# A change to a kernel

A Trainium2 kernel in Tile for eight cores. Each change is traced through the code before it is run; then its result is given, and at the end why.

## The inputs

From the reference program:

~~~python
D_MODEL = 1024
BATCH = 1
SEQ = 512
DEPTH = 2
GRID_W = 64
CTX_LEN = 256
HEAD_DIM = 64
GQA_Q_HEADS = 8
GQA_KV_HEADS = 2
GQA_GROUP = GQA_Q_HEADS // GQA_KV_HEADS
DIFF_HEADS = 4
DIFF_V_DIM = 2 * HEAD_DIM
CONV_CH = 512
CONV_WIDTH = 31
D_FF = -(-8 * D_MODEL // (3 * 256)) * 256
Q_BLOCK = 128
ROPE_THETA = 10000.0
EPS = 1e-6
ATTN_SCALE = HEAD_DIM ** -0.5
GQA_Q_W = GQA_Q_HEADS * HEAD_DIM
GQA_KV_W = GQA_KV_HEADS * HEAD_DIM
DIFF_QK_W = DIFF_HEADS * 2 * HEAD_DIM
DIFF_V_W = DIFF_HEADS * DIFF_V_DIM
CONV_IN_W = 2 * CONV_CH
IN_WIDTHS = (GQA_Q_W, GQA_KV_W, GQA_KV_W, DIFF_QK_W, DIFF_QK_W, DIFF_V_W, CONV_IN_W)
D_IN = sum(IN_WIDTHS)
IN_OFFSETS = tuple(int(v) for v in np.cumsum(IN_WIDTHS)[:-1])
N_BRANCH = 3
kernel_name = "hybrid_gqa_diffattn_conformer_prefix_dit"
~~~

The reference program's inputs, by name, type and shape, before any split over the cores:

~~~text
x: bfloat16 [1, 512, 1024]
c: bfloat16 [1, 1024]
ctx: bfloat16 [1, 256, 1024]
c_ctx: bfloat16 [1024]
w_mod: bfloat16 [2, 1024, 6144]
b_mod: bfloat16 [2, 6144]
g_norm1: bfloat16 [2, 1024]
w_in: bfloat16 [2, 1024, 3328]
w_gate: bfloat16 [2, 1024, 3072]
b_gate: bfloat16 [2, 3072]
g_q_gqa: bfloat16 [2, 64]
g_k_gqa: bfloat16 [2, 64]
g_q_diff: bfloat16 [2, 64]
g_k_diff: bfloat16 [2, 64]
lambda_q1: bfloat16 [2, 64]
lambda_k1: bfloat16 [2, 64]
lambda_q2: bfloat16 [2, 64]
lambda_k2: bfloat16 [2, 64]
g_subln: bfloat16 [2, 128]
w_dw: bfloat16 [2, 31, 512]
b_dw: bfloat16 [2, 512]
g_conv_ln: bfloat16 [2, 512]
b_conv_ln: bfloat16 [2, 512]
w_a: bfloat16 [2, 512, 1024]
w_b: bfloat16 [2, 512, 1024]
w_c: bfloat16 [2, 512, 1024]
w_out: bfloat16 [2, 1024, 1024]
g_norm2: bfloat16 [2, 1024]
w_ffn_in: bfloat16 [2, 1024, 5632]
w_ffn_out: bfloat16 [2, 2816, 1024]
~~~

## The kernel

This version passes the check below. Parts that the changes do not touch are left out, as marked.

~~~python
import math
import ml_dtypes
import numpy as np
from concourse import bass, mybir
AF = mybir.ActivationFunctionType
ALU = mybir.AluOpType
AX = mybir.AxisListType
BF = mybir.dt.bfloat16
F32 = mybir.dt.float32
I32 = mybir.dt.int32
FR = mybir.dt.float32r
G8 = [list(range(8))]
W8 = ("core_a", "core_b", "hbm")
EPS = 1e-6
D = 1024
NT = 768
CT = 256
FF = 2816
FS = 352
def input_shard_spec():
    return {
        "x": (None, None, W8),
# ... lines 23 to 35 left out
def _rope_table():
    t = np.arange(512)
    row, col = (t // 64).astype(np.float32), (t % 64).astype(np.float32)
    inv = (10000.0 ** (-np.arange(16, dtype=np.float32) / 16)).astype(np.float32)
    ang = np.stack([row[:, None] * inv, col[:, None] * inv], axis=1)
    c, s = np.cos(ang), np.sin(ang)
    cc = np.stack([c, c], axis=2).reshape(512, 64)
    ss = np.stack([-s, s], axis=2).reshape(512, 64)
    return np.concatenate([cc, ss], axis=1).astype(np.float32)
def kernel(tc, ins, outs):
    Kernel(tc, ins, outs).run()
class Kernel:
    def __init__(self, tc, ins, outs):
        self.tc, self.nc, self.ins, self.out = tc, tc.nc, ins, outs[0]
        self.cm = None
        self.recent = []
    def open_block(self, name, sems, bufs, skip=0):
        if self.cm is not None:
            self.cm.__exit__(None, None, None)
        self.r = {k: pool.tile(shape, dt, name=f"r_{name}_{k}", **kw) for k, (pool, shape, dt, kw) in bufs.items()}
        self.cm = self.tc.collective(
            replica_groups=G8, shared_outs=[t[:] for t in self.r.values()], sems=sems + skip, stream=name
        )
        self.cc = self.cm.__enter__()
        self.free = list(self.cc.sems)[skip:]
    def close_block(self):
        self.cm.__exit__(None, None, None)
        self.cm = None
    def send(self, *transfers):
        sem = self.free.pop(0)
        tot = 0
        for dst, src, pat, sizes in transfers:
            tot += self.cc.remote_dma_broadcast_einops(dst, src, remote_sem=sem, repeat=pat, sizes=sizes)
        self.cc.wait_inc(sem, tot, acquire=[t[0] for t in transfers])
    def load(self, out, in_, pace=None):
        nc = self.nc
        if pace is not None:
            if len(self.recent) >= pace:
                nc.sync.keepalive_nop([nc.sync.lower_ap(self.recent[-pace])])
            self.recent.append(out)
        nc.sync.dma_start(out=out, in_=in_)
    def fence(self, ap):
        self.nc.sync.keepalive_nop([self.nc.sync.lower_ap(ap)])
    def psA(self):
        return self.pA.tile([128, 2, 512], F32, name="psA", tag="A")
    def psS(self):
        return self.pS.tile([128, 512], F32, name="psS", tag="S")
    def psT(self):
        return self.pS.tile([128, 1024], BF, name="psT", tag="S")
    def warm(self, n):
        ps = self.psS()
        for _ in range(n):
            self.nc.tensor.matmul(ps[:], lhsT=self.idb[:], rhs=self.wsrc[:], start=True, stop=True)
    def rsqrt(self, v, n, eps):
        y = self.sb.tile([128, n], F32, name="rs_y", tag=f"rs_y{n}", bufs=3)
        x = self.sb.tile([128, n], F32, name="rs_x", tag=f"rs_x{n}", bufs=3)
        self.nc.gpsimd.tensor_scalar(out=x[:], in0=v, scalar1=eps, scalar2=None, op0=ALU.add)
        self.nc.gpsimd.tensor_tensor(out=y[:], in0=x[:], in1=self.mhalf[:, 0:n], op=ALU.pow)
        return y
    def run(self):
        tc = self.tc
# ... lines 97 to 101 left out
        ):
            with tc.sbuf_pool(name="p0", bufs=1) as self.ph:
                self.setup()
                self.open_b0()
                for c in range(3):
                    self.norm_a(0, c, f"sr{c}")
                list(self.mods(0, [0, 1]))
                self.weights0()
                self.stagger(self.norm_b(0, 0, c, f"sr{c}", f"hT{c}") for c in range(3))
                self.warm(10)
                self.setup2()
                self.project(0)
            with tc.sbuf_pool(name="p1", bufs=1, reuse_waits="tile") as self.ph:
                self.recent = []
                self.weights2(0)
                self.tab1 = self.tables(1)
                next(self.tab1)
                self.weights3(0)
                self.wmod(0, [2, 3, 4, 5])
                self.weights1()
                self.wmod(1, [0, 1, 2])
                self.attention(0)
                self.ffn_phase(0)
                self.project(1)
                self.attention(1)
                self.ffn_phase(1)
    def open_b0(self):
        sb = self.sb
        b = {f"sr{c}": (sb, [128, 8, 2], F32, {"tag": f"sr{c}"}) for c in range(3)}
        b.update({f"hT{c}": (self.ph, [128, 8, CT], FR, {}) for c in range(3)})
        self.open_block("b0", 6, b, skip=40)
    def open_attn(self, l):
        sb = self.sb
        lat = l == 1
        chunks = (1, 2) if lat else (0, 1, 2)
        b = {}
        if not lat:
            b["csr0"] = (sb, [128, 8, 4], F32, {"tag": "csr0"})
        b["csr1"] = (sb, [128, 8, 8], F32, {"tag": "csr1"})
        for c in chunks:
            b[f"og{c}"] = (sb, [128, 4, CT], BF, {"tag": f"og{c}"})
            b[f"od{c}"] = (sb, [128, 8, 128], BF, {"tag": f"od{c}"})
            b[f"oc{c}"] = (sb, [128, 4, CT], BF, {"tag": f"oc{c}"})
        self.open_block(f"at{l}", (len(chunks) * 3 + (1 if lat else 2)), b)
    def open_ffn(self, l):
        sb, ph = self.sb, self.ph
        chunks = (1, 2) if l else (0, 1, 2)
        b = {}
        for c in chunks:
            b[f"m{c}"] = (ph, [128, 8, CT], BF, {"tag": f"hT{c}_0"})
            b[f"sr{c}"] = (sb, [128, 8, 2], F32, {"tag": f"sr{c}"})
            b[f"h{c}"] = (ph, [128, 8, CT], BF, {"tag": f"hT{c}_1"})
        for c in chunks[:2]:
            b[f"f{c}"] = (ph, [128, 8, 2, CT], BF, {"tag": "hr", "bufs": 2})
            b[f"fb{c}"] = (ph, [128, 6, CT], BF, {"tag": "hrb", "bufs": 2})
        n = len(chunks) * 3 + 2
        if l:
            b["x1"] = (ph, [128, 8, 2, 128], BF, {"tag": "hT0_0"})
# ... lines 160 to 162 left out
    def open_next(self):
        sb, ph = self.sb, self.ph
        b = {"f2": (ph, [128, 8, 2, CT], BF, {"tag": "hr", "bufs": 2}), "fb2": (ph, [128, 6, CT], BF, {"tag": "hrb", "bufs": 2})}
        for c in range(3):
            b[f"sr{c}"] = (sb, [128, 8, 2], F32, {"tag": f"sr{c}"})
            b[f"hT{c}"] = (ph, [128, 8, CT], BF, {"tag": f"hT{c}_0"})
        self.open_block("nx", 7, b)
    def setup(self):
        nc, sb, ins = self.nc, self.sb, self.ins
        pid = self.spid = nc.sync.partition_id()
        self.par = nc.tensor.partition_id() % 2
        self.apar = nc.scalar.partition_id() % 2
        load = self.load
# ... lines 176 to 178 left out
        W = self.W = [{}, {}]
        self.idb = sb.tile([128, 128], BF, name="idb")
        load(self.idb[:], idb_d[:, :])
        xin = self.ph.tile([128, 6, 128], BF, name="xin")
        load(xin[:, 0:2, :], ins["ctx"][0].rearrange("(b p) f -> p b f", p=128))
        load(xin[:, 2:6, :], ins["x"][0].rearrange("(b p) f -> p b f", p=128))
        cin = self.ph.tile([16, 128], BF, name="cin")
        load(cin[0:8, :], ins["c"][0].rearrange("(k p) -> k p", p=128))
        load(cin[8:16, :], ins["c_ctx"].rearrange("(k p) -> k p", p=128))
        vrow = self.ph.tile([16, 128], BF, name="vrow")
        load(vrow[0:12, :], ins["b_mod"].rearrange("l (q n) -> (l q) n", q=6)[:, bass.ds(pid * 128, 128)])
        load(vrow[12:14, :], ins["g_norm1"][:, :])
        load(vrow[14:16, :], ins["g_norm2"][:, :])
        self.idf = sb.tile([128, 128], F32, name="idf")
        load(self.idf[:], idf_d[:, :])
        self.wmod(0, [0, 1])
        self.onesb = sb.tile([128, 1], BF, name="onesb")
        nc.vector.memset(self.onesb[:], 1.0)
        onesf = self.ph.tile([128, 192], F32, name="onesf0")
        nc.gpsimd.memset(onesf[:], 0.0)
        nc.gpsimd.memset(onesf[:, 64:192], 1.0)
        self.onesr = sb.tile([128, 128], FR, name="onesr")
        nc.vector.tensor_copy(self.onesr[:], onesf[:, 64:192])
        self.half = sb.tile([128, 2, 128], FR, name="half")
# ... lines 203 to 206 left out
        self.mhalf = sb.tile([128, 10], F32, name="mhalf")
        nc.gpsimd.memset(self.mhalf[:], -0.5)
        self.wsrc = sb.tile([128, 512], BF, name="wsrc")
        nc.vector.memset(self.wsrc[:], 0.0)
        self.mask2 = sb.tile([128, 2], F32, name="mask2")
# ... lines 212 to 214 left out
        csil = self.ph.tile([16, 2, 128], BF, name="csil")
        cth = self.ph.tile([16, 128], F32, name="cth")
        nc.scalar.activation(out=cth[:], in_=cin[:], func=AF.Tanh, scale=0.5)
        nc.vector.scalar_tensor_tensor(out=cth[:], in0=cth[:], scalar=1.0, in1=cin[:], op0=ALU.add, op1=ALU.mult)
        nc.vector.tensor_scalar_mul(out=cth[:], in0=cth[:], scalar1=0.5)
        nc.vector.tensor_copy(csil[:, 0], cth[:])
        nc.vector.tensor_tensor(out=csil[:, 1], in0=cth[:], in1=csil[:, 0], op=ALU.subtract)
        self.cT = sb.tile([128, 8, 4], BF, name="cT")
# ... lines 223 to 231 left out
        self.vec = sb.tile([128, 90], F32, name="vec")
        nc.vector.tensor_copy(self.vec[:, 0:16], pv[:, 0:16])
        self.xf = sb.tile([128, NT], F32, name="xf")
# ... lines 235 to 239 left out
        self.mod = [sb.tile([128, 6, 2], F32, name=f"mod{l}") for l in range(2)]
        self.aa = [sb.tile([128, 2, 2], F32, name=f"aa{l}") for l in range(2)]
        self.gtm = [sb.tile([128, 2, 2], F32, name=f"gtm{l}") for l in range(2)]
    def setup2(self):
        nc, sb, ins = self.nc, self.sb, self.ins
        pid = self.spid
        load = self.load
        tab = self.tables(0)
        next(tab)
        vrow2 = self.ph.tile([6, 128], BF, name="vrow2")
        load(vrow2[0:6, :], ins["b_gate"].rearrange("l (q n) -> (l q) n", q=3)[:, bass.ds(pid * 128, 128)])
        vrow3 = self.ph.tile([68, 2, 64], BF, name="vrow3")
# ... lines 252 to 255 left out
        gsub = self.ph.tile([128, 2, 128], BF, name="gsub")
        load(gsub[:], ins["g_subln"][:, :].partition_broadcast(128))
        lamt = self.ph.tile([128, 4, 2, 64], BF, name="lamt")
# ... lines 259 to 262 left out
        self.tab0 = tab
        self.idr = sb.tile([128, 128], FR, name="idr")
        nc.vector.tensor_copy(self.idr[:], self.idf[:])
        self.k0 = sb.tile([64, NT], FR, name="k0")
        self.q0 = sb.tile([64, NT], FR, name="q0")
        self.kd = sb.tile([128, NT], FR, name="kd")
        self.qd = sb.tile([128, 384], FR, name="qd")
        self.vg = sb.tile([128, 6, 64], BF, name="vg")
        self.vd = sb.tile([128, 6, 128], BF, name="vd")
        self.ul = sb.tile([128, 512 + 30], BF, name="ul")
        self.uc = sb.tile([128, 256 + 30], BF, name="uc")
# ... lines 274 to 277 left out
    def _setup3(self, vrow2, vrow3, gsub, lamt):
        nc, sb = self.nc, self.sb
# ... lines 280 to 284 left out
        wh = sb.tile([128, 62], F32, name="wh")
        nc.vector.tensor_scalar_mul(out=wh[:], in0=self.vec[:, 28:90], scalar1=0.5)
        id2 = sb.tile([128, 64], F32, name="id2")
        nc.vector.tensor_tensor(out=id2[:], in0=self.idf[:, 0:64], in1=self.idf[:, 64:128], op=ALU.add)
        self.wh, self.id2 = wh, id2
        self.hb = sb.tile([128, 6], F32, name="hb")
        nc.vector.tensor_scalar_mul(out=self.hb[:], in0=self.vec[:, 16:22], scalar1=0.5)
        self.lnh = sb.tile([128, 4], F32, name="lnh")
# ... lines 293 to 295 left out
        for l in range(2):
            lam_init = 0.8 - 0.6 * math.exp(-0.3 * l)
            gsl = sb.tile([128, 128], F32, name=f"gsl{l}")
            nc.vector.tensor_scalar_mul(out=gsl[:], in0=gsub[:, l, :], scalar1=1.0 - lam_init)
            self.gsubs.append(gsl)
            lp = self.ph.tile([128, 2, 64], F32, name=f"lp{l}")
            ld = self.ph.tile([128, 2], F32, name=f"ld{l}")
# ... lines 303 to 306 left out
            nl = sb.tile([128, 1], F32, name=f"nl{l}")
# ... lines 308 to 311 left out
        self.wd = [self.build_wd(0)]
    def wmod(self, l, qs):
        W = self.W[l].setdefault("mod", {})
        src = self.ins["w_mod"][l].rearrange("(k p) (q n) -> q p k n", p=128, q=6)
        for q in qs:
            W[q] = self.ph.tile([128, 8, 128], BF, name=f"wmod{l}_{q}", tag="wst", bufs=4 if l == 0 and q < 2 else 3)
            self.load(W[q][:], src[q][:, :, bass.ds(self.spid * 128, 128)], pace=3)
# ... lines 319 to 332 left out
    def gate_cols(self, l):
        wg = self.ins["w_gate"][l].rearrange("(k p) (q n) -> q p k n", p=128, q=3)
        return [wg[q][:, :, bass.ds(self.spid * 128, 128)] for q in range(3)]
    def weights0(self):
        nc, w, ph = self.nc, self.W[0], self.ph
        w["qkv"] = ph.tile([128, 8, 448], FR, name="wqkv0")
        w["dq"] = ph.tile([128, 8, 128], FR, name="wdq0")
        w["cv"] = ph.tile([128, 8, 128], FR, name="wcv0")
        w["g"] = ph.tile([128, 3, 8, 128], FR, name="wg0")
        c = self.win_cols(0)
        def stage(dst, *srcs):
            st = ph.tile([128, 8, 128], BF, name="wst", tag="wst", bufs=4)
            o = 0
            for s in srcs:
                n = s.shape[-1]
                self.load(st[:, :, o : o + n], s, pace=3)
                o += n
            return lambda: nc.scalar.copy(dst, st[:, :, 0:o])
# ... lines 351 to 359 left out
    def weights1(self):
        w, ph = self.W[1], self.ph
        w["qkv"] = ph.tile([128, 8, 448], BF, name="wqkv1")
        w["dq"] = ph.tile([128, 8, 128], BF, name="wdq1")
        w["cv"] = ph.tile([128, 8, 128], BF, name="wcv1")
        w["g"] = ph.tile([128, 3, 8, 128], BF, name="wg1")
# ... lines 366 to 376 left out
    def weights2(self, l):
        w, ins = self.W[l], self.ins
        for nm in ("w_a", "w_b", "w_c"):
            t = w[nm] = self.ph.tile([128, 4, 128], BF, name=f"{nm}{l}", tag=nm)
            if nm == "w_b":
                self.load(t[:], ins[nm][l].rearrange("(h p) n -> p h n", p=128), pace=3)
            else:
                src = ins[nm][l].rearrange("(R a b) n -> a R b n", R=8, a=4)
                for a in range(4):
                    self.load(t[:, a, :], src[a], pace=3)
        w["out"] = self.ph.tile([128, 8, 128], BF, name=f"wout{l}", tag="wout")
        self.load(w["out"][:], ins["w_out"][l].rearrange("(k p) n -> p k n", p=128), pace=3)
    def weights3(self, l):
        w, ins = self.W[l], self.ins
        fin = ins["w_ffn_in"][l].rearrange("(k p) n -> p k n", p=128)
        w["fi"] = self.ph.tile([128, 8, 2, FS], BF, name=f"wfi{l}", tag="wfi")
        self.load(w["fi"][:, :, 0, :], fin[:, :, bass.ds(self.spid * FS, FS)], pace=3)
        self.load(w["fi"][:, :, 1, :], fin[:, :, bass.ds(self.spid * FS + FF, FS)], pace=3)
        w["fo"] = self.ph.tile([128, 8, 2, 128], BF, name=f"wfo{l}", tag="wfo")
        w["fo2"] = self.ph.tile([128, 6, 128], BF, name=f"wfo2{l}", tag="wfo2")
        srci = ins["w_ffn_out"][l].rearrange("(R i) n -> i R n", R=8)
        for k in range(2):
            self.load(w["fo"][:, :, k, :], srci[k * 128 : (k + 1) * 128], pace=3)
        srcr = ins["w_ffn_out"][l].rearrange("(R i) n -> R i n", R=8)
        for a in range(6):
            self.load(w["fo2"][:, a, :], srcr[:, 256 + a * 16 : 272 + a * 16, :], pace=3)
    def tables(self, l):
        nc, sb, ph = self.nc, self.sb, self.ph
        rr = ph.tile([128, 6, 128], F32, name="rr", tag="mm", bufs=2)
        gg = ph.tile([128, 2, 4, 64], F32, name="gg", tag="mm", bufs=2)
        gb = ph.tile([128, 4, 64], BF, name="gb", tag="gb")
# ... lines 408 to 411 left out
        src = self.rope_d.rearrange("(c r p) n -> p c r n", r=2, p=128)
# ... lines 413 to 422 left out
        CG = sb.tile([128, 2, 10, 64], F32, name=f"CG{l}", tag="CG")
        SG = sb.tile([128, 2, 10, 64], F32, name=f"SG{l}", tag="SG")
        GC = sb.tile([128, 10, 64], F32, name=f"GC{l}", tag="GC")
# ... lines 426 to 447 left out
    def build_wd(self, l):
        wd = self.sb.tile([128, 31, 64], BF, name=f"wd{l}", tag="wd")
        self.nc.vector.tensor_tensor(
            out=wd[:],
            in0=self.id2[:].unsqueeze(1).to_broadcast([128, 31, 64]),
            in1=self.wh[:, l * 31 : (l + 1) * 31].unsqueeze(2).to_broadcast([128, 31, 64]),
            op=ALU.mult,
        )
        return wd
    def mods(self, l, qs):
        nc = self.nc
        q0, n = qs[0], len(qs)
        pm = self.psS()
        for i, q in enumerate(qs):
            for k in range(8):
                nc.tensor.matmul(
                    pm[:, 4 * i : 4 * i + 4], lhsT=self.W[l]["mod"][q][:, k, :], rhs=self.cT[:, k, :], start=(k == 0), stop=(k == 7)
                )
        yield
        m = self.mod[l]
        mv = m[:, q0 : q0 + n, :]
        pv = pm[:, 0 : 4 * n].rearrange("p (q v s) -> p q v s", v=2, s=2)
        nc.vector.tensor_tensor(
            out=mv, in0=pv[:, :, 0, :], in1=self.vec[:, l * 6 + q0 : l * 6 + q0 + n].unsqueeze(2).to_broadcast([128, n, 2]), op=ALU.add
        )
        nc.vector.tensor_tensor(out=mv, in0=pv[:, :, 1, :], in1=mv, op=ALU.add)
        if 1 in qs:
            self.scale_col(l, 0)
        if 4 in qs:
            self.scale_col(l, 1)
        if 5 in qs:
            for i, q in ((0, 2), (1, 5)):
                nc.vector.tensor_scalar_mul(out=self.gtm[l][:, i, :], in0=m[:, q, :], scalar1=0.5)
        yield
    def scale_col(self, l, i):
        nc = self.nc
        nc.vector.tensor_scalar(
            out=self.aa[l][:, i, :],
            in0=self.mod[l][:, 1 + 3 * i, :],
            scalar1=1.0,
            scalar2=self.vec[:, 12 + 2 * i + l : 13 + 2 * i + l],
            op0=ALU.add,
            op1=ALU.mult,
        )
    def norm_a(self, i, c, key):
        nc, sb = self.nc, self.sb
        xs = self.xf[:, c * CT : (c + 1) * CT]
        sq = sb.tile([128, CT], BF, name="sq", tag="sq", bufs=2)
        nc.scalar.activation(out=sq[:], in_=xs, func=AF.Square, scale=1.0 / 32)
        ps = self.psS()
        for b in range(2):
            nc.tensor.matmul(ps[:, b : b + 1], lhsT=sq[:, b * 128 : (b + 1) * 128], rhs=self.onesb[:], start=True, stop=True)
        st = sb.tile([128, 2], F32, name="st", tag="st", bufs=3)
        nc.vector.tensor_copy(st[:], ps[:, 0:2])
        self.send((self.r[key][:], st[:], "R p f -> S p R f", None))
    def norm_b(self, l, i, c, key, dst):
        nc, sb = self.nc, self.sb
        s = 1 if c == 0 else 0
        xs = self.xf[:, c * CT : (c + 1) * CT]
        ss = sb.tile([128, 2], F32, name="ss", tag="ss", bufs=3)
        nc.vector.tensor_reduce(out=ss[:], in_=self.r[key][:].rearrange("p r b -> p b r"), axis=AX.X, op=ALU.add)
        rs = self.rsqrt(ss[:], 2, EPS)
        yield
        dg = sb.tile([128, 2, 128], FR, name="dg", tag="dg", bufs=2)
        for b in range(2):
            nc.vector.tensor_scalar(out=dg[:, b], in0=self.idf[:], scalar1=rs[:, b : b + 1], scalar2=None, op0=ALU.mult)
        pb = self.psS()
        nc.tensor.matmul(pb[:, 0:CT], lhsT=self.onesr[:], rhs=dg[:].rearrange("p b t -> p (b t)"), start=True, stop=True)
        yield
        hf = sb.tile([128, CT], F32, name="hf", tag="hf")
        nc.vector.scalar_tensor_tensor(
            out=hf[:], in0=xs, scalar=self.aa[l][:, i, s : s + 1], in1=pb[:, 0:CT], op0=ALU.mult, op1=ALU.mult
        )
        wide = l == 0 and i == 0
        ho = sb.tile([128, CT], FR if wide else BF, name="ho", tag="ho", bufs=2)
        nc.vector.tensor_scalar(out=ho[:], in0=hf[:], scalar1=self.mod[l][:, 3 * i, s : s + 1], scalar2=None, op0=ALU.add)
        self.send((self.r[dst][:], ho[:], "R p f -> S p R f", None))
        yield
    def stagger(self, gens):
        gens = list(gens)
        n = len(gens)
        for t in range(n + 2):
            for i in range(n - 1, -1, -1):
                if 0 <= t - i < 3:
                    next(gens[i])
    def qkv_mm(self, l, c, hT, queries):
        nc, sb, ph, w = self.nc, self.sb, self.ph, self.W[l]
        ps = self.psA()
        for b in range(2):
            lt = lambda k: hT[:, k, b * 128 : (b + 1) * 128]
            for k in range(8):
                nc.tensor.matmul(
                    ps[:, 0, b * 256 : (b + 1) * 256], lhsT=lt(k), rhs=w["qkv"][:, k, 0:256], start=(k == 0), stop=(k == 7)
                )
            for k in range(8):
                nc.tensor.matmul(
                    ps[:, 1, 128 + b * 192 : 320 + b * 192], lhsT=lt(k), rhs=w["qkv"][:, k, 256:448], start=(k == 0), stop=(k == 7)
                )
        n = 8
        if queries:
            n = 10
            if l == 0:
                hq = ph.tile([128, 8, 128], FR, name="hq", tag="hq")
                nc.scalar.copy(hq[:], hT[:, :, bass.ds(self.apar * 128, 128)])
            for k in range(8):
                nc.tensor.matmul(
                    ps[:, 1, 0:128],
                    lhsT=hq[:, k, :] if l == 0 else hT[:, k, bass.ds(self.par * 128, 128)],
                    rhs=w["dq"][:, k, :],
                    start=(k == 0),
                    stop=(k == 7),
                )
        return ps, n
    def qkv_post(self, l, c, ps, n):
        nc, sb, ph = self.nc, self.sb, self.ph
        pf = ps[:].rearrange("p a b -> p (a b)")
        pq = pf[:, 0 : n * 64]
        d3 = lambda a: a.rearrange("p (n d) -> p n d", d=64)
        sc = ph.tile([128, 3, 640], F32, name="sc", tag="hr", bufs=2)
        nc.scalar.activation(out=sc[:, 0, 0 : n * 64], in_=pq, func=AF.Square, scale=0.125)
        pv = ps[:, 1, 128:512].rearrange("p (b v) -> p b v", b=2)
        nc.scalar.copy(self.vg[:, 2 * c : 2 * c + 2, 0:64], pv[:, :, 0:64])
        nc.scalar.copy(self.vd[:, 2 * c : 2 * c + 2, 0:128], pv[:, :, 64:192])
        ss = sb.tile([128, n], F32, name="qss", tag=f"qss{n}", bufs=2)
        nc.vector.tensor_reduce(out=ss[:], in_=d3(sc[:, 0, 0 : n * 64]), axis=AX.X, op=ALU.add)
        rs = self.rsqrt(ss[:], n, EPS)
        yield
        xn = sc[:, 0, 0 : n * 64]
        nc.vector.tensor_tensor(out=d3(xn), in0=d3(pq), in1=rs[:].unsqueeze(2).to_broadcast([128, n, 64]), op=ALU.mult)
        mm = ph.tile([128, 2, 640], FR, name="mm", tag="mm", bufs=2)
        m1, t2 = mm[:, 0], mm[:, 1]
        tab = self.GC[:] if c == 0 else self.CG[:, c - 1]
        nc.vector.tensor_tensor(out=d3(m1[:, 0 : n * 64]), in0=d3(xn), in1=tab[:, 0:n, :], op=ALU.mult)
        parts = [m1]
        if c:
            v = lambda a: a.rearrange("p (g h f) -> p g h f", h=2, f=16)
            sg = self.SG[:, c - 1].rearrange("p n d -> p (n d)")
            for h in range(2):
                nc.vector.tensor_tensor(
                    out=v(t2[:, 0 : n * 64])[:, :, h, :],
                    in0=v(xn)[:, :, 1 - h, :],
                    in1=v(sg[:, 0 : n * 64])[:, :, h, :],
                    op=ALU.mult,
                )
            parts.append(t2)
        yield parts
    def qkv_tr(self, l, c, parts, queries):
        nc = self.nc
        pt = self.psA()
        blocks = [(0, 0), (256, 128), (128, 256), (384, 384)] + ([(512, 512)] if queries else [])
        ptf = pt[:].rearrange("p a b -> p (a b)")
        for src, dst in blocks:
            for j, m in enumerate(parts):
                nc.tensor.matmul(
                    ptf[:, dst : dst + 128], lhsT=m[:, src : src + 128], rhs=self.idr[:], start=(j == 0), stop=(j == len(parts) - 1)
                )
        tok = slice(c * CT, (c + 1) * CT)
        nc.scalar.copy(self.kd[:, tok], ptf[:, 256:512])
        nc.scalar.copy(self.k0[:, tok], ptf[64:128, 0:256])
        if queries:
            nc.scalar.copy(self.qd[:, c * 128 : (c + 1) * 128], ptf[:, 512:640])
            nc.scalar.copy(self.q0[:, tok], ptf[0:64, 0:256])
    def conv_in(self, l, c, hT):
        nc, sb, w = self.nc, self.sb, self.W[l]
        ps = self.psS()
        for k in range(8):
            nc.tensor.matmul(ps[:, 0:CT], lhsT=w["cv"][:, k, :], rhs=hT[:, k, :], start=(k == 0), stop=(k == 7))
        tg = sb.tile([64, CT], F32, name="cvt", tag="cvt")
        nc.scalar.activation(out=tg[:], in_=ps[64:128, 0:CT], func=AF.Tanh, scale=0.5)
        u = self.uc if c == 0 else self.ul
        o = 15 + (0 if c == 0 else (c - 1) * CT)
        for h in range(2):
            nc.vector.scalar_tensor_tensor(
                out=u[64 * h : 64 * h + 64, o : o + CT], in0=tg[:], scalar=1.0, in1=ps[0:64, 0:CT], op0=ALU.add, op1=ALU.mult
            )
    def conv_unit(self, l, lat):
        nc, sb = self.nc, self.sb
        u = self.ul if lat else self.uc
        hs = 256 if lat else 128
        nb = hs // 128
        wd = self.wd[l]
        ps = [self.psS(), self.psS()]
        for tt in range(16):
            for r in range(2):
# ... lines 632 to 634 left out
                for h in range(2):
                    nc.tensor.matmul(
                        ps[r][64 * h : 64 * h + 64, 0:hs],
                        lhsT=wd[64 * r : 64 * r + 64, t, :],
                        rhs=u[64 * r : 64 * r + 64, h * hs + t : h * hs + t + hs],
                        start=(tt == 0),
# ... lines 641 to 643 left out
        y = sb.tile([128, 2, hs], F32, name="cy", tag=f"cy{int(lat)}")
# ... lines 645 to 647 left out
        yield 1
        pst = self.psS()
        for v in range(2):
            for b in range(nb):
                o = (v * nb + b) * 2
                nc.tensor.matmul(pst[:, o : o + 2], lhsT=y[:, v, b * 128 : (b + 1) * 128], rhs=self.mask2[:], start=True, stop=True)
        n = 2 * nb
        st = sb.tile([128, 2 * n], F32, name="cst", tag="cst", bufs=2)
        nc.vector.tensor_scalar_mul(out=st[:], in0=pst[:, 0 : 2 * n], scalar1=1.0 / 512)
        self.send((self.r[f"csr{int(lat)}"][:], st[:], "R p f -> S p R f", None))
        yield 1
        yield 1
        sr = self.r[f"csr{int(lat)}"]
        ss = sb.tile([128, 2, n], F32, name="css", tag="css", bufs=2)
        nc.vector.tensor_reduce(
            out=ss[:].rearrange("p v n -> p (v n)"), in_=sr[:].rearrange("p r n -> p n r"), axis=AX.X, op=ALU.add
        )
        var = sb.tile([128, n], F32, name="cvar", tag="cvar", bufs=2)
# ... lines 666 to 670 left out
        rm = sb.tile([128, n], F32, name="crm", tag="crm", bufs=2)
        nc.vector.tensor_tensor(out=rm[:], in0=ss[:, 0], in1=rs[:], op=ALU.mult)
        pb = self.psS()[:].rearrange("p (v t) -> p v t", v=2)
        for v, sc in enumerate((rs, rm)):
            dg = sb.tile([128, 4, 128], FR, name="cdg", tag="cdg")
            for j in range(n):
                nc.vector.tensor_scalar(out=dg[:, (j % 2) * nb + j // 2], in0=self.idf[:], scalar1=sc[:, j : j + 1], scalar2=None, op0=ALU.mult)
            for h in range(2):
                nc.tensor.matmul(
                    pb[:, v, 0:hs],
                    lhsT=self.half[:, h],
                    rhs=dg[:, h * nb : (h + 1) * nb].rearrange("p b t -> p (b t)"),
                    start=(h == 0),
                    stop=(h == 1),
                )
        yield 1
        z = sb.tile([128, hs], F32, name="cz", tag="cz")
# ... lines 688 to 692 left out
        th = sb.tile([128, hs], F32, name="cth2", tag="cth2")
        nc.scalar.activation(out=th[:], in_=z[:], func=AF.Tanh)
        yield 1
        o = sb.tile([128, hs], BF, name="co", tag="co", bufs=2)
        nc.vector.scalar_tensor_tensor(out=o[:], in0=th[:], scalar=1.0, in1=z[:], op0=ALU.add, op1=ALU.mult)
        pat = "R (a b) f -> S (R b) a f"
        if lat:
            for h in range(2):
                self.send((self.r[f"oc{1 + h}"][:], o[64 * h : 64 * h + 64, :], pat, {"a": 4}))
        else:
            oc = self.r["oc0"]
            self.send((oc[:, :, 0:128], o[0:64, :], pat, {"a": 4}), (oc[:, :, 128:256], o[64:128, :], pat, {"a": 4}))
    def score(self, q, k, nkey):
        nc, sb = self.nc, self.sb
        ps = self.psA()
        pf = ps[:].rearrange("p a b -> p (a b)")
        for s0 in range(0, nkey, 512):
            s1 = min(nkey, s0 + 512)
            nc.tensor.matmul(pf[:, s0:s1], lhsT=q, rhs=k[:, s0:s1], start=True, stop=True)
        return pf[:, 0:nkey]
    def rowmax(self, pf):
        mx = self.sb.tile([128, 1], F32, name="mx", tag="mx", bufs=4)
        self.nc.vector.reduce_max(mx[:], pf, axis=AX.X, negate=True)
        return mx
    def expo(self, pf, mx, p):
        sm = self.sb.tile([128, 1], F32, name="sm", tag="sm", bufs=4)
        self.nc.scalar.activation(out=p, in_=pf, func=AF.Exp, bias=mx[:], accum_out=sm[:])
        return sm
    def recip(self, sm):
        r = self.sb.tile([128, 1], F32, name="rc", tag="rc", bufs=4)
        self.nc.vector.reciprocal(r[:], sm[:])
        return r
    def flip(self, p, nk):
        pt = self.psT()
        for t in range(nk):
            self.nc.tensor.transpose(pt[:, t * 128 : (t + 1) * 128], p[:, t * 128 : (t + 1) * 128], self.idb[:])
        return pt
    def unflip(self, pt, nk):
        pT = self.sb.tile([128, 768], BF, name="pT", tag="pT", bufs=2)
        h = nk * 64
        self.nc.vector.tensor_copy(pT[:, 0:h], pt[:, 0:h])
        self.nc.scalar.copy(pT[:, h : 2 * h], pt[:, h : 2 * h])
        return pT
    def gqa_unit(self, l, c, b):
        nc, sb = self.nc, self.sb
        nk = 2 if c == 0 else 6
        n = nk * 128
        t0 = c * CT + b * 128
        pf = self.score(self.q0[:, t0 : t0 + 128], self.k0, n)
        yield
        mx = self.rowmax(pf)
        yield
        p = sb.tile([128, NT], BF, name="pe", tag="pe", bufs=3)
        sm = self.expo(pf, mx, p[:, 0:n])
        yield
        r = self.recip(sm)
        nc.vector.tensor_scalar(out=p[:, 0:n], in0=p[:, 0:n], scalar1=r[:], scalar2=None, op0=ALU.mult)
        pt = self.flip(p, nk)
        yield
        pT = self.unflip(pt, nk)
        yield
        if b == 0:
            self.pog = self.psS()
        po = self.pog[0:64, b * 128 : (b + 1) * 128]
        for t in range(nk):
            nc.tensor.matmul(po, lhsT=self.vg[:, t, :], rhs=pT[:, t * 128 : (t + 1) * 128], start=(t == 0), stop=(t == nk - 1))
        yield
        if b == 1:
            ogs = sb.tile([64, CT], BF, name="ogs", tag="ogs", bufs=2)
            nc.scalar.copy(ogs[:], self.pog[0:64, 0:CT])
            self.send((self.r[f"og{c}"][:], ogs[:], "R (a b) f -> S (R b) a f", {"a": 4}))
        yield
    def diff_unit(self, l, c, m):
        nc, sb = self.nc, self.sb
        nk = 2 if c == 0 else 6
        n = nk * 128
        if m == 0:
            self.pp[c] = self.ph.tile([128, 2, NT], F32, name="pp", tag="hr", bufs=2)
        pp = self.pp[c]
        rows = slice(64 * m, 64 * m + 64)
        pf = self.score(self.qd[rows, c * 128 : (c + 1) * 128], self.kd[rows], n)
        yield
        mx = self.rowmax(pf)
# ... lines 776 to 782 left out
                yield
        nc.vector.tensor_tensor(out=r[:], in0=r[:], in1=self.nlam[l][:], op=ALU.mult)
        p = sb.tile([128, NT], BF, name="pe", tag="pe", bufs=3)
        nc.vector.scalar_tensor_tensor(
            out=p[:, 0:n], in0=pp[:, 1, 0:n], scalar=r[:], in1=pp[:, 0, 0:n], op0=ALU.mult, op1=ALU.add
        )
        pt = self.flip(p, nk)
        yield
        pT = self.unflip(pt, nk)
        yield
        po = self.psS()
        for t in range(nk):
            nc.tensor.matmul(po[:, 0:128], lhsT=pT[:, t * 128 : (t + 1) * 128], rhs=self.vd[:, t, :], start=(t == 0), stop=(t == nk - 1))
        sq = sb.tile([128, 128], F32, name="dsq", tag="dsq", bufs=2)
        ss = sb.tile([128, 1], F32, name="dss", tag="dss", bufs=2)
        nc.scalar.activation(out=sq[:], in_=po[:, 0:128], func=AF.Square, scale=1.0 / math.sqrt(128.0), accum_out=ss[:])
        rs = self.rsqrt(ss[:], 1, EPS)
        yield
        db = sb.tile([128, 128], BF, name="db", tag="db", bufs=2)
        nc.vector.scalar_tensor_tensor(out=db[:], in0=po[:, 0:128], scalar=rs[:], in1=self.gsubs[l][:], op0=ALU.mult, op1=ALU.mult)
        pt = self.psT()
        nc.tensor.transpose(pt[:, 0:128], db[:], self.idb[:])
        ods = sb.tile([128, 128], BF, name="ods", tag="ods", bufs=2)
        nc.scalar.copy(ods[:], pt[:, 0:128])
        self.send((self.r[f"od{c}"][:], ods[:], "R p f -> S p R f", None))
        yield
    def attention(self, l):
        chunks = (1, 2) if l else (0, 1, 2)
        self.pp = {}
        units = []
        for c in chunks:
            units += [self.gqa_unit(l, c, 0), self.gqa_unit(l, c, 1), self.diff_unit(l, c, 0), self.diff_unit(l, c, 1)]
        fill = list(self.fillers)
        conv = []
        if not l:
            conv.append(self.conv_unit(l, False))
        conv.append(self.conv_unit(l, True))
        step = lambda i: next(units[i]) if 0 <= i < len(units) else None
        cv = pend = iter(())
        mods = [] if l else [(0, [2]), (0, [3]), (0, [4]), (0, [5])]
        step(0)
        for j in range(len(units) + 4):
            step(j + 1)
            step(j)
            step(j - 2)
            step(j)
            step(j - 1)
            step(j - 2)
            step(j - 3)
            if not next(cv, 0):
                if conv:
                    cv = conv.pop(0)
                    next(cv)
            if fill and j >= 2:
                fill.pop(0)()
            next(pend, None)
            if mods and j >= 3:
                pend = self.mods(*mods.pop(0))
                next(pend)
        for c in [cv] + conv:
            for _ in c:
                pass
        for f in fill:
            f()
        next(pend, None)
        for m in mods:
            list(self.mods(*m))
    def gate(self, l, c, q, hT):
        nc, w = self.nc, self.W[l]
        if q == 0:
            self.tg[c] = self.sb.tile([128, 3, CT], F32, name=f"tg{c}", tag=f"tg{c}")
        ps = self.psS()
        for k in range(8):
            nc.tensor.matmul(ps[:, 0:CT], lhsT=w["g"][:, q, k, :], rhs=hT[:, k, :], start=(k == 0), stop=(k == 7))
        nc.scalar.activation(
            out=self.tg[c][:, q, :], in_=ps[:, 0:CT], func=AF.Tanh, scale=0.5, bias=self.hb[:, l * 3 + q : l * 3 + q + 1]
        )
    def merge(self, l, c):
        nc, sb, w, tg = self.nc, self.sb, self.W[l], self.tg[c]
# ... lines 862 to 865 left out
        )
        for q, (nm, src) in enumerate(srcs):
            ps = self.psS()
            for k in range(4):
                nc.tensor.matmul(ps[:, 0:CT], lhsT=w[nm][:, k, :], rhs=src[:, k, :], start=(k == 0), stop=(k == 3))
            nc.vector.scalar_tensor_tensor(
                out=tg[:, q], in0=tg[:, q, :], scalar=1.0, in1=ps[:, 0:CT], op0=ALU.add, op1=ALU.mult
            )
        nc.vector.tensor_tensor(out=tg[:, 0], in0=tg[:, 0], in1=tg[:, 1], op=ALU.add)
        mg = sb.tile([128, CT], BF, name="mg", tag="mg", bufs=2)
        nc.vector.tensor_tensor(out=mg[:], in0=tg[:, 0], in1=tg[:, 2], op=ALU.add)
        self.send((self.r[f"m{c}"][:], mg[:], "R p f -> S p R f", None))
    def out_proj(self, l, c):
        nc, w = self.nc, self.W[l]
        mr = self.r[f"m{c}"]
        ps = self.psS()
        for k in range(8):
            nc.tensor.matmul(ps[:, 0:CT], lhsT=w["out"][:, k, :], rhs=mr[:, k, :], start=(k == 0), stop=(k == 7))
        return ps
    def residual(self, l, i, c, ps):
        nc = self.nc
        s = 1 if c == 0 else 0
        xs = self.xf[:, c * CT : (c + 1) * CT]
        nc.vector.scalar_tensor_tensor(
            out=xs, in0=ps[:, 0:CT], scalar=self.gtm[l][:, i, s : s + 1], in1=xs, op0=ALU.mult, op1=ALU.add
        )
    def ffn_in(self, l, c, hT, tab):
        nc, sb, w = self.nc, self.sb, self.W[l]
        hid = sb.tile([128, 3, CT], BF, name="hid", tag="hid", bufs=2)
        for j in range(3):
            n = 128 if j < 2 else 96
            ps = self.psS()[:].rearrange("p (g t) -> p g t", g=2)
            for g in range(2):
                for k in range(8):
                    nc.tensor.matmul(
                        ps[0:n, g, :], lhsT=w["fi"][:, k, g, j * 128 : j * 128 + n], rhs=hT[:, k, :], start=(k == 0), stop=(k == 7)
                    )
            th = self.ph.tile([128, CT], F32, name="fth", tag="fth")
            nc.scalar.activation(out=th[0:n], in_=ps[0:n, 0, :], func=AF.Tanh, scale=0.5)
            s = self.ph.tile([128, CT], F32, name="fs", tag="fs", bufs=2)
            nc.vector.scalar_tensor_tensor(out=s[0:n], in0=th[0:n], scalar=1.0, in1=ps[0:n, 0, :], op0=ALU.add, op1=ALU.mult)
            nc.vector.tensor_tensor(out=hid[0:n, j], in0=s[0:n], in1=ps[0:n, 1, :], op=ALU.mult)
            next(tab, None)
        return hid
    def ffn_send(self, c, hid):
        f, fb = self.r[f"f{c}"], self.r[f"fb{c}"]
        self.send(
            (f[:], hid[:, 0:2, :], "R p k f -> S p R k f", None),
            (fb[:], hid[0:96, 2, :], "R (a b) f -> S (R b) a f", {"a": 6}),
        )
        return f, fb
    def ffn_out(self, l, c, hr, hr2):
        nc, w = self.nc, self.W[l]
        ps = self.psS()
        n = 0
        for r in range(8):
            for k in range(2):
                nc.tensor.matmul(ps[:, 0:CT], lhsT=w["fo"][:, r, k, :], rhs=hr[:, r, k, :], start=(n == 0), stop=False)
                n += 1
        for a in range(6):
            nc.tensor.matmul(ps[:, 0:CT], lhsT=w["fo2"][:, a, :], rhs=hr2[:, a, :], start=False, stop=(a == 5))
        return ps
    def finish(self, c):
        nc, sb = self.nc, self.sb
        xb = sb.tile([128, CT], BF, name="xb", tag="sq", bufs=2)
        nc.scalar.copy(xb[:], self.xf[:, c * CT : (c + 1) * CT])
        pt = self.psT()
        for b in range(2):
            nc.tensor.transpose(pt[:, b * 128 : (b + 1) * 128], xb[:, b * 128 : (b + 1) * 128], self.idb[:])
        xo = sb.tile([128, 2, 128], BF, name="xo", tag="mg", bufs=2)
        nc.vector.tensor_copy(xo[:].rearrange("p b f -> p (b f)"), pt[:, 0:CT])
        xr = self.r[f"x{c}"]
        self.send((xr[:], xo[:], "R p b f -> S p R b f", None))
        for b in range(2):
            t0 = (c - 1) * CT + b * 128
            nc.sync.dma_start(out=self.out[0, t0 : t0 + 128, :].rearrange("p (r f) -> p r f", r=8), in_=xr[:, :, b, :])
    def project(self, l):
        hT = {c: self.r[f"hT{c}"] for c in range(3)}
        self.tg = {}
        q = lambda c: not (l == 1 and c == 0)
        first = l == 0
        post, parts = {}, {}
        def mm(c):
            post[c] = self.qkv_post(l, c, *self.qkv_mm(l, c, hT[c], q(c)))
        def post_a(c):
            next(post[c])
        def post_b(c):
            parts[c] = next(post[c])
        tr = lambda c: self.qkv_tr(l, c, parts[c], q(c))
        cin = lambda c: self.conv_in(l, c, hT[c])
        gate = lambda c, i: self.gate(l, c, i, hT[c])
        gl = [(c, i) for c in ((0, 1, 2) if first else (1, 2)) for i in range(3)]
        def g():
            gate(*gl.pop(0))
        mm(0)
        post_a(0)
        if first:
            list(self.tab0)
            s3 = self.setup3()
            self.cast_cv()
            casts = self.cast_g()
        mm(1)
        post_b(0)
        post_a(1)
        tr(0)
        if first:
            cin(0)
            casts[0]()
        mm(2)
        if first:
            next(s3)
        post_b(1)
        if first:
            next(s3)
        post_a(2)
        tr(1)
        if first:
            casts[1]()
            casts[2]()
        cin(1)
        g()
        g()
        g()
        self.open_attn(l)
        if first:
            list(s3)
        post_b(2)
        cin(2)
        if first:
            g()
            g()
        tr(2)
        while first and gl:
            g()
        self.fillers = [lambda c=c, i=i: gate(c, i) for c, i in gl]
    def ffn_phase(self, l):
        chunks = (1, 2) if l else (0, 1, 2)
        self.ro = self.r
        self.open_ffn(l)
        for c in chunks:
            self.merge(l, c)
        ps = {}
        prev = None
        def close(c):
            self.residual(l, 0, c, ps[c])
            self.norm_a(1, c, f"sr{c}")
        for c in chunks:
            ps[c] = self.out_proj(l, c)
            if prev is not None:
                close(prev)
            prev = c
        close(prev)
        hid, f = {}, {}
        tab = iter(())
        if l == 0:
            tab = self.tab1
            list(self.mods(1, [0, 1, 2]))
            self.wmod(1, [3, 4, 5])
            self.weights2(1)
        self.stagger(self.norm_b(l, 1, c, f"sr{c}", f"h{c}") for c in chunks)
        for c in chunks:
            hid[c] = self.ffn_in(l, c, self.r[f"h{c}"], tab)
            if c == 2 and l == 0:
                self.open_next()
            f[c] = self.ffn_send(c, hid[c])
        if l == 0:
            for c in (0, 1):
                ps[c] = self.ffn_out(l, c, *f[c])
            for c in (0, 1):
                self.residual(l, 1, c, ps[c])
                self.norm_a(0, c, f"sr{c}")
            list(self.mods(1, [3, 4, 5]))
            nb = [self.norm_b(1, 0, c, f"sr{c}", f"hT{c}") for c in range(3)]
            next(nb[0])
            next(nb[1])
            next(nb[0])
            next(nb[0])
            ps[2] = self.ffn_out(l, 2, *f[2])
            next(nb[1])
            next(nb[1])
            self.residual(l, 1, 2, ps[2])
            self.norm_a(0, 2, "sr2")
            for _ in range(3):
                next(nb[2])
            self.weights3(1)
            list(tab)
            self.wd.append(self.build_wd(1))
        else:
            for c in chunks:
                ps[c] = self.ffn_out(l, c, *f[c])
                self.residual(l, 1, c, ps[c])
                self.finish(c)
            self.close_block()
~~~

## The check

Each version is built for the chip and then run in the instruction-level simulator with its race detector on. The run must end, and the outputs must be finite and agree with the reference within bounds. A version can fail by a data race, a semaphore race, a deadlock, NaN or inf, wrong values, a read of memory that it has not written, or a refusal by the build. The simulator fills memory that was never written with NaN and refuses most reads of bytes that still belong to an earlier tile. Tile gives a tile its slot at its first write; tiles of one tag take their slots in the order in which the code first writes them, while other ready work may be reordered; a deadlock over slots is found when the kernel is built. The race detector takes semaphore waits and drains, with what follows from them, as order. Queue order serves between TensorE's matmuls and transposes, except in the row-tile case below; on another engine it does not order a compute instruction's write after an earlier compute instruction's read, whatever the distance. It also counts as data races, when nothing orders them, two engines on one PSUM bank and 32-partition quadrant, reads included; two matmuls from different row tiles of one tiling mode into one bank and quadrant; and two Pool instructions in which different Q7 cores both read or both write the same 16 partitions, the cores being counted from each operand's start partition. A wait on an engine's compute instruction covers its earlier compute instructions. Most reads of SBUF or PSUM bytes last written under another tensor's name are refused, padding included.

## Change 1, to the kernel above

~~~diff
--- before.py
+++ after.py
@@ -122,7 +122,7 @@
                 self.wmod(1, [0, 1, 2])
                 self.attention(0)
                 self.ffn_phase(0)
-                self.project(1)
+                self.project(1, self.late)
                 self.attention(1)
                 self.ffn_phase(1)
     def open_b0(self):
@@ -593,19 +593,19 @@
         yield parts
     def qkv_tr(self, l, c, parts, queries):
         nc = self.nc
-        pt = self.psA()
-        blocks = [(0, 0), (256, 128), (128, 256), (384, 384)] + ([(512, 512)] if queries else [])
-        ptf = pt[:].rearrange("p a b -> p (a b)")
-        for src, dst in blocks:
+        ptf = self.psS()
+        pq = self.psS() if queries else None
+        blocks = [(0, ptf, 0), (256, ptf, 128), (128, ptf, 256), (384, ptf, 384)] + ([(512, pq, 0)] if queries else [])
+        for src, pt, dst in blocks:
             for j, m in enumerate(parts):
                 nc.tensor.matmul(
-                    ptf[:, dst : dst + 128], lhsT=m[:, src : src + 128], rhs=self.idr[:], start=(j == 0), stop=(j == len(parts) - 1)
+                    pt[:, dst : dst + 128], lhsT=m[:, src : src + 128], rhs=self.idr[:], start=(j == 0), stop=(j == len(parts) - 1)
                 )
         tok = slice(c * CT, (c + 1) * CT)
         nc.scalar.copy(self.kd[:, tok], ptf[:, 256:512])
         nc.scalar.copy(self.k0[:, tok], ptf[64:128, 0:256])
         if queries:
-            nc.scalar.copy(self.qd[:, c * 128 : (c + 1) * 128], ptf[:, 512:640])
+            nc.scalar.copy(self.qd[:, c * 128 : (c + 1) * 128], pq[:, 0:128])
             nc.scalar.copy(self.q0[:, tok], ptf[0:64, 0:256])
     def conv_in(self, l, c, hT):
         nc, sb, w = self.nc, self.sb, self.W[l]
@@ -728,11 +728,13 @@
             self.nc.tensor.transpose(pt[:, t * 128 : (t + 1) * 128], p[:, t * 128 : (t + 1) * 128], self.idb[:])
         return pt
     def unflip(self, pt, nk):
-        pT = self.sb.tile([128, 768], BF, name="pT", tag="pT", bufs=2)
-        h = nk * 64
-        self.nc.vector.tensor_copy(pT[:, 0:h], pt[:, 0:h])
-        self.nc.scalar.copy(pT[:, h : 2 * h], pt[:, h : 2 * h])
-        return pT
+        h = nk // 2
+        a = self.sb.tile([128, 3, 128], BF, name="pTa", tag="pTa", bufs=2)
+        b = self.sb.tile([128, 3, 128], BF, name="pTb", tag="pTb", bufs=2)
+        v = pt[:].rearrange("p (n t) -> p n t", t=128)
+        self.nc.vector.tensor_copy(a[:, 0:h], v[:, 0:h])
+        self.nc.scalar.copy(b[:, 0:h], v[:, h : 2 * h])
+        return [a[:, t] for t in range(h)] + [b[:, t] for t in range(h)]
     def gqa_unit(self, l, c, b):
         nc, sb = self.nc, self.sb
         nk = 2 if c == 0 else 6
@@ -755,7 +757,7 @@
             self.pog = self.psS()
         po = self.pog[0:64, b * 128 : (b + 1) * 128]
         for t in range(nk):
-            nc.tensor.matmul(po, lhsT=self.vg[:, t, :], rhs=pT[:, t * 128 : (t + 1) * 128], start=(t == 0), stop=(t == nk - 1))
+            nc.tensor.matmul(po, lhsT=self.vg[:, t, :], rhs=pT[t], start=(t == 0), stop=(t == nk - 1))
         yield
         if b == 1:
             ogs = sb.tile([64, CT], BF, name="ogs", tag="ogs", bufs=2)
@@ -792,7 +794,7 @@
         yield
         po = self.psS()
         for t in range(nk):
-            nc.tensor.matmul(po[:, 0:128], lhsT=pT[:, t * 128 : (t + 1) * 128], rhs=self.vd[:, t, :], start=(t == 0), stop=(t == nk - 1))
+            nc.tensor.matmul(po[:, 0:128], lhsT=pT[t], rhs=self.vd[:, t, :], start=(t == 0), stop=(t == nk - 1))
         sq = sb.tile([128, 128], F32, name="dsq", tag="dsq", bufs=2)
         ss = sb.tile([128, 1], F32, name="dss", tag="dss", bufs=2)
         nc.scalar.activation(out=sq[:], in_=po[:, 0:128], func=AF.Square, scale=1.0 / math.sqrt(128.0), accum_out=ss[:])
@@ -939,7 +941,7 @@
         for b in range(2):
             t0 = (c - 1) * CT + b * 128
             nc.sync.dma_start(out=self.out[0, t0 : t0 + 128, :].rearrange("p (r f) -> p r f", r=8), in_=xr[:, :, b, :])
-    def project(self, l):
+    def project(self, l, late=()):
         hT = {c: self.r[f"hT{c}"] for c in range(3)}
         self.tg = {}
         q = lambda c: not (l == 1 and c == 0)
@@ -958,43 +960,63 @@
         def g():
             gate(*gl.pop(0))
         mm(0)
-        post_a(0)
         if first:
-            list(self.tab0)
+            post_a(0)
+            next(self.tab0)
             s3 = self.setup3()
+            mm(1)
             self.cast_cv()
             casts = self.cast_g()
-        mm(1)
-        post_b(0)
-        post_a(1)
-        tr(0)
-        if first:
+            post_b(0)
+            post_a(1)
+            next(s3)
+            list(self.tab0)
+            mm(2)
+            casts[0]()
+            tr(0)
+            post_b(1)
+            post_a(2)
             cin(0)
-            casts[0]()
-        mm(2)
-        if first:
-            next(s3)
-        post_b(1)
-        if first:
-            next(s3)
-        post_a(2)
-        tr(1)
-        if first:
             casts[1]()
+            tr(1)
+            g()
+            cin(1)
             casts[2]()
-        cin(1)
-        g()
-        g()
-        g()
-        self.open_attn(l)
-        if first:
-            list(s3)
-        post_b(2)
-        cin(2)
-        if first:
             g()
             g()
-        tr(2)
+            g()
+            cin(2)
+            self.open_attn(l)
+            post_b(2)
+            g()
+            g()
+            tr(2)
+            list(s3)
+        else:
+            for _ in late:
+                pass
+            post_a(0)
+            mm(1)
+            post_b(0)
+            post_a(1)
+            mm(2)
+            tr(0)
+            post_b(1)
+            post_a(2)
+            self.fence(hT[2][:])
+            self.weights2(1)
+            self.weights3(1)
+            cin(1)
+            list(self.tab1)
+            tr(1)
+            self.wd.append(self.build_wd(1))
+            cin(2)
+            g()
+            g()
+            g()
+            self.open_attn(l)
+            post_b(2)
+            tr(2)
         while first and gl:
             g()
         self.fillers = [lambda c=c, i=i: gate(c, i) for c, i in gl]
@@ -1020,9 +1042,10 @@
         if l == 0:
             tab = self.tab1
             list(self.mods(1, [0, 1, 2]))
+        self.stagger(self.norm_b(l, 1, c, f"sr{c}", f"h{c}") for c in chunks)
+        if l == 0:
+            self.fence(self.r["h2"][:])
             self.wmod(1, [3, 4, 5])
-            self.weights2(1)
-        self.stagger(self.norm_b(l, 1, c, f"sr{c}", f"h{c}") for c in chunks)
         for c in chunks:
             hid[c] = self.ffn_in(l, c, self.r[f"h{c}"], tab)
             if c == 2 and l == 0:
@@ -1034,22 +1057,12 @@
             for c in (0, 1):
                 self.residual(l, 1, c, ps[c])
                 self.norm_a(0, c, f"sr{c}")
-            list(self.mods(1, [3, 4, 5]))
-            nb = [self.norm_b(1, 0, c, f"sr{c}", f"hT{c}") for c in range(3)]
-            next(nb[0])
-            next(nb[1])
-            next(nb[0])
-            next(nb[0])
             ps[2] = self.ffn_out(l, 2, *f[2])
-            next(nb[1])
-            next(nb[1])
             self.residual(l, 1, 2, ps[2])
             self.norm_a(0, 2, "sr2")
-            for _ in range(3):
-                next(nb[2])
-            self.weights3(1)
-            list(tab)
-            self.wd.append(self.build_wd(1))
+            list(self.mods(1, [3, 4, 5]))
+            self.stagger(self.norm_b(1, 0, c, f"sr{c}", f"hT{c}") for c in range(2))
+            self.late = self.norm_b(1, 0, 2, "sr2", "hT2")
         else:
             for c in chunks:
                 ps[c] = self.ffn_out(l, c, *f[c])
~~~

### Trace

1. The hunks in order.
   - `run`: `project(1, self.late)`.
   - `qkv_tr`: one two-bank A tile becomes one or two one-bank S tiles.
   - `unflip`: tag pT becomes pTa and pTb, and a list of APs is returned. Both `po` matmul loops take `pT[t]`.
   - `project`: reordered for layer 0. For layer 1 it gains the late norm, a fence, `weights2(1)`, `weights3(1)`, the rest of `tab1`, and `build_wd(1)`.
   - `ffn_phase`: `wmod(1,[3,4,5])` moves behind a fence on h2, `weights2(1)` leaves, and the nx norms are regrouped.

2. `qkv_tr` banks. `ptf = self.psS()` is [128,512] fp32, one 2 KiB bank. The blocks land at columns 0, 128, 256 and 384, ending at 512, which fits. `pq` takes columns 0:128 of its own bank. Each block opens with `start=(j == 0)` and ends before the next block starts. The Trainium skill's PSUM page says `first_mm` clears bits over the bank and not data, so finished blocks survive. The copies read `ptf[:, 256:512]`, `ptf[64:128, 0:256]`, `ptf[0:64, 0:256]` and `pq[:, 0:128]`, all written. With `queries` false (layer 1, c=0) `pq` is None and is not touched.

3. Can the S slots lock up? `ptf` and `pq` are written and then read by ScalarE copies that depend on nothing later, so each frees. The A tag loses a user: `mm(2)` takes the slot of `mm(0)`, whose last reader is the `d3(pq)` read in `post_b(0)`. In both layers that stands before `mm(2)`. The number of buffers is in the left-out part of `run`, but the demand on A only falls.

4. `unflip`. `v` is [128,8,128]. For nk=6, h=3: a gets blocks 0..2 and b gets 3..5. For nk=2, h=1: a gets block 0 and b gets block 1. The list has nk entries, so `pT[t]` for t=0..nk-1 is exactly what was written, and slots 1 and 2 of a short tile are never read. Each tile is 768 bytes, two tags times two buffers make 3072, as 2 × 1536 did. VectorE and ScalarE read one PSUM bank here, a pair that would collide if loose. Both instructions go through one tile, `pt`, and same-bank accesses of two engines in a tensor are serialized. `lhsT=pT[t]` is 128×128 bf16 in SBUF, legal.

5. Layer 0 order: tiles. The sc tag (hr, two buffers) goes sc0, sc1, sc2; sc2 is written in `post_a(2)`, and sc0 was last read in `post_b(0)`. The mm tag has rr and gg from `tables(0)` ahead. The mm tile of `post_b(0)` needs a slot that rr or gg may hold until `list(self.tab0)`, later in the text. Is that a cycle? The remaining printed table work writes CG, SG and GC in `sb` and takes nothing from `post_b(0)`; it can be scheduled while the mm write waits, so no cycle shows.

6. Does `post_b(0)` find GC? It needs `self.GC` after one further `next(self.tab0)`. Where `tables` yields is left out, so this cannot be decided. `post_b(1)`, which uses CG and SG, follows `list(self.tab0)`.

7. Gates and `hb`. `gate` uses `self.hb`, made in `_setup3`. Formerly two `next(s3)` preceded the first `g()`; now there is one, and `list(s3)` comes last. If the first yield sits before `self.hb`, the build would stop on a missing attribute. The yields are in left-out lines. `wd[0]`, `gsubs` and `nlam` come from `list(s3)`, still before `attention(0)`. The first `g()` is (0, q=0), after `casts[0]` and `casts[1]`; the later ones follow `casts[2]`. What each cast covers is left out also.

8. Layer 0 gate count: nine pairs; 1 + 3 + 2 = 6 calls, then the `while` takes 3. No pair is lost.

9. `ffn_phase(0)`. The h2 fence follows the stagger, whose last `next` sent h2 and attached the wait. At that point `self.r` is still the ffn block, because `open_next` comes later, so the key exists. Could the SP queue wait on something behind itself? The nop needs h2 arrivals, and each core's h2 send depends on m, sr and norms traced earlier, none needing `wmod`. The wst tag has three slots: `wmod1_0..2` were read by `mods(1, [0,1,2])` earlier. The pacing nop before wmod1_3 reads wmod1_0, and only then is its slot rewritten. No cycle.

10. nx block semaphores: f2/fb2 one, sr0, sr1, sr2, hT0, hT1, hT2: seven sends against `open_block("nx", 7, b)`. Each `pop(0)` is unique, and the order is the same on all cores. `stagger` with n=2 runs t=0..3 and gives each generator three steps, so both sends occur.

11. `self.late` is a generator, so its body runs in `project(1)`: after `mm(0)`, before `mm(2)` and before `open_attn(1)`. `self.r` and `self.cc` are still nx, so `sr2`, `hT2` and the seventh semaphore are right. Its residual and `norm_a(0, 2, "sr2")` were traced before. hT2 is written before its first reader.

12. Moved loads. `w_a`, `wout`, `wfi` and `wfo` of layer 1 replace tiles last read in `merge(0)`, `out_proj(0)` and `ffn_out(0)`, all traced earlier. Their readers are in `ffn_phase(1)`. The pacing nops read wmod1_3..5 first; those tiles keep their slots, for no later wst tile is printed. The hT2 fence lies inside the nx block and follows the late send.

13. `list(self.tab1)` now follows `post_b(0)` and `post_b(1)`. Nine `next(tab, None)` calls in `ffn_in` have already advanced it. If more yields remained, `post_b(1)` would use unfinished tables. The count is left out, but nine steps are many for building three tables. `build_wd(1)` precedes `attention(1)`, and wd0's readers were in `attention(0)`.

14. Weighing. No printed line gives a fault. The riskiest new printed access is the late hT2 transfer, closed by its place before `mm(2)` and `open_attn(l)`, with the seventh semaphore free. The remaining doubt is generator yields (`hb`, GC, CG), which lie in unseen lines and would show as a build stop or wrong values. The forecast is that it passes.

Verdict before the run: it passes the check (chance of passing: 73 in 100).

### Result

The version deadlocked.

~~~text
concourse.bass_interp.DeadlockException: Deadlock detected!
Tile mm_505 (needed by I-506, InstTensorTensor from kernel.py::580) is waiting for a slot of tag 'mm' (without tag= or offset=, a tile's tag is its name) of pool 'p0' (bufs=2); all of that tag's slots are held by gg_337, rr_336.
If the tiles on a line above must be live at the same time, raise bufs= for their tag or give some of them another tag.
Core 0, ins I-512, InstTensorReduce from kernel.py::572 deadlocked waiting for instruction I-506, InstTensorTensor from kernel.py::580 to start in instruction I-512
Core 0, ins I-515, InstTensorScalarPtr from kernel.py::92 deadlocked waiting for instruction I-512, InstTensorReduce from kernel.py::572 to complete in instruction I-515
Core 0, ins I-516, InstTensorTensor from kernel.py::93 deadlocked waiting for instruction I-515, InstTensorScalarPtr from kernel.py::92 to complete in instruction I-516
Core 0, ins I-517, InstTensorCopy from kernel.py::280 deadlocked waiting for instruction I-512, InstTensorReduce from kernel.py::572 to start in instruction I-517
Core 0, ins I-520, InstMatmult from kernel.py::283 deadlocked waiting for instruction I-517, InstTensorCopy from kernel.py::280 to complete in instruction I-520
Core 0, ins I-521, InstTensorCopy from kernel.py::284 deadlocked waiting for instruction I-520, InstMatmult from kernel.py::283 to complete in instruction I-521
Core 0, ins I-521, InstTensorCopy from kernel.py::284 deadlocked waiting for instruction I-517, InstTensorCopy from kernel.py::280 to start in instruction I-521
Core 0, ins I-523, InstTensorScalarPtr from kernel.py::286 deadlocked waiting for instruction I-521, InstTensorCopy from kernel.py::284 to complete in instruction I-523
Core 0, ins I-525, InstTensorTensor from kernel.py::288 deadlocked waiting for instruction I-523, InstTensorScalarPtr from kernel.py::286 to start in instruction I-525
Core 0, ins I-527, InstTensorScalarPtr from kernel.py::291 dead
~~~

## Trying a fix

The message says mm_505, written by I-506 in `post_b(0)`, needs a slot of tag `mm`; rr_336 and gg_337 hold both. Change 1 replaced `list(self.tab0)` by one `next(self.tab0)` and traced the rest after `post_b(0)`, `post_a(1)` and `next(s3)`. Step 5 saw this order but assumed the table work could pass the waiting write. I-512, the `post_a(1)` reduce, waits for I-506 to start, and setup work through kernel.py::291 waits behind it, where the message is cut. The table work that frees `rr` and `gg` likely queues there too; its lines are left out. The tables must be finished before the first `mm` write, as in the passing kernel. More slots would cost space. `list(self.tab1)` also follows two `mm` writes on layer 1, so it moves too.

~~~diff
--- before.py
+++ after.py
@@ -963,5 +963,5 @@
         if first:
             post_a(0)
-            next(self.tab0)
+            list(self.tab0)
             s3 = self.setup3()
             mm(1)
@@ -971,5 +971,4 @@
             post_a(1)
             next(s3)
-            list(self.tab0)
             mm(2)
             casts[0]()
@@ -996,4 +995,5 @@
             for _ in late:
                 pass
+            list(self.tab1)
             post_a(0)
             mm(1)
@@ -1008,5 +1008,4 @@
             self.weights3(1)
             cin(1)
-            list(self.tab1)
             tr(1)
             self.wd.append(self.build_wd(1))
~~~

All uses of `rr` and `gg` then precede the first `mm` write on both layers, so each slot can free without work behind that write. No tile or slot is added. The cut message lists kernel.py::291 right after the first setup step, so `hb` exists before the first gate. What remains is a second fault hidden so far in the moved loads, the late norm or the S tiles of `qkv_tr`; the printed orders show none. Chance of passing: 77 in 100.

The patched version passed the check.

The run confirms that table work traced ahead of `post_b(0)` ends the slot deadlock; not run on a chip. It cures the fault and gives up the late `list(self.tab0)`. The queueing of the table work was a guess at left-out lines, and no run tested the `tab1` move alone.

## Why change 1 failed

Tiles of one tag take their slots in the order of their first writes, and a slot frees only after its holder's last use, so with `bufs=2` a third tile needs one holder's readers able to run without it. The rule is Tile's; the check states when a tile gets its slot and in which order the tiles of one tag are first written. Before the change, `list(self.tab0)` stood ahead of `mm(1)` and `post_b(0)`, so the table work came before the claimant in code order.

On a chip. The build stops while the instructions are being ordered, so no program exists and nothing reaches a chip.

The trace in hindsight. Step 5 had the right tag, holders and claimant, then closed with "it can be scheduled while the mm write waits, so no cycle shows". That other ready work may be reordered does not promise that later-traced work overtakes a blocked write. The step's "takes nothing from `post_b(0)`" considers data, not order. It also calls the table work printed, but the printed lines only allocate `CG`, `SG` and `GC`; the instructions that fill them are left out.

Step 6 judged the same move by whether `self.GC` exists. Step 14's "No printed line gives a fault" missed that the two `mm` slots, their holders and the late `list(self.tab0)` are all printed, and it left a slot deadlock out of its remaining doubts.

Step 13 weighed the late `list(self.tab1)` by unfinished tables alone. Tag `mm` also has two slots in pool `p1`, so unfinished table work would put the same slot question there. Whether nine `next(tab, None)` calls spend the generator rests on left-out lines, and the patched version moves the call ahead of `post_a(0)`.

Step 12 names no reader of layer 0's `wfi` tile: its last reader is `ffn_in(0)`, not `merge(0)`, `out_proj(0)` or `ffn_out(0)`. That call is traced earlier too, so the step's conclusion holds.

Steps 2, 4 and 8 recount correctly: four blocks end at column 512; 2 × 2 × 768 = 3072 bytes; 6 + 3 gates make nine.

To carry over. When a change moves the rest of a generator behind a tile of the same tag, count the tag's slots and see that, in code order, enough holders have had their last use before the next tile's first write to leave it a slot. Where that does not hold, do not rely on the scheduler to pull the releases forward.
